# A change to a kernel

A Trainium2 kernel in raw Bass. Each change is traced through the code before it is run; then its result is given, and at the end why.

## The inputs

From the reference program:

~~~python
D_MODEL = 2048
BATCH = 1
SEQ = 256
DEPTH = 1
BRANCH_W = D_MODEL // 2
N_BRANCHES = 3
CONV_A_WIDTH = 31
ATT_PATTERNS = ((128, 1), (512, 4), (2048, 16))
ATT_GROUPS = len(ATT_PATTERNS)
ATT_HEADS = 8
ATT_HEAD_DIM = BRANCH_W // ATT_HEADS
ATT_W = ATT_GROUPS * ATT_HEADS * ATT_HEAD_DIM
ATT_BLOCK = 128
CONV_C_WIDTH = 3
OFF_Q = 2 * BRANCH_W
OFF_K = OFF_Q + ATT_W
OFF_V = OFF_K + ATT_W
OFF_C = OFF_V + ATT_W
OFF_G = OFF_C + 3 * BRANCH_W
N_IN = OFF_G + N_BRANCHES * D_MODEL
MOE_EXPERTS = 64
MOE_TOPK = 8
MOE_GROUPS = 8
MOE_TOPK_GROUPS = 4
MOE_FFN = D_MODEL // 8
MOE_SHARED_FFN = MOE_FFN
MOE_ROUTED_SCALE = 2.5
MOE_BLOCK = 128
LN_EPS = 1e-5
NEG_INF = -1e30
kernel_name = "hybrid_gated_conformer_dilated_shortconv_moe"
_drawn_inputs = setup_inputs
def setup_inputs(seed: int = 0) -> dict:
    key = jax.random.key(seed)
    ks = jax.random.split(key, 21)
    L, D, F = DEPTH, D_MODEL, MOE_FFN
    beta = (8.0 * DEPTH) ** -0.25
    def nrm(k, shape, scale):
        return jax.random.normal(k, shape, jnp.float32) * scale
    return {
        "x": nrm(ks[0], (BATCH, SEQ, D), 1.0),
        "w_in": nrm(ks[1], (L, D, N_IN), D ** -0.5),
        "conv_a_w": nrm(ks[2], (L, CONV_A_WIDTH, BRANCH_W), CONV_A_WIDTH ** -0.5),
        "conv_a_b": nrm(ks[3], (L, BRANCH_W), 0.01),
        "ln_a_g": 1.0 + nrm(ks[4], (L, BRANCH_W), 0.01),
        "ln_a_b": nrm(ks[5], (L, BRANCH_W), 0.01),
        "conv_c_w": nrm(ks[6], (L, CONV_C_WIDTH, BRANCH_W), CONV_C_WIDTH ** -0.5),
        "w_branch": nrm(ks[7], (L, N_BRANCHES, BRANCH_W, D), BRANCH_W ** -0.5),
        "w_out": nrm(ks[8], (L, D, D), D ** -0.5 * beta),
        "ln1_g": 1.0 + nrm(ks[9], (L, D), 0.01),
        "ln1_b": nrm(ks[10], (L, D), 0.01),
        "router_w": nrm(ks[11], (L, D, MOE_EXPERTS), D ** -0.5),
        "router_bias": nrm(ks[12], (L, MOE_EXPERTS), 0.01),
        "w_gate": nrm(ks[13], (L, MOE_EXPERTS, D, F), D ** -0.5),
        "w_up": nrm(ks[14], (L, MOE_EXPERTS, D, F), D ** -0.5),
        "w_down": nrm(ks[15], (L, MOE_EXPERTS, F, D), F ** -0.5 * beta),
        "ws_gate": nrm(ks[16], (L, D, MOE_SHARED_FFN), D ** -0.5),
        "ws_up": nrm(ks[17], (L, D, MOE_SHARED_FFN), D ** -0.5),
        "ws_down": nrm(ks[18], (L, MOE_SHARED_FFN, D), MOE_SHARED_FFN ** -0.5 * beta),
        "ln2_g": 1.0 + nrm(ks[19], (L, D), 0.01),
        "ln2_b": nrm(ks[20], (L, D), 0.01),
    }
def setup_inputs(seed=0):
    import zlib
    import numpy as np
    out = dict(_drawn_inputs(seed))
    spreads = {}
    factors = {'conv_a_b': 3.419, 'ln_a_g': 4.488, 'ln_a_b': 10.77, 'ln2_g': 33.893, 'ln2_b': 33.377}
    for name, (base, spread) in spreads.items():
        noise = np.random.default_rng([zlib.crc32(name.encode()), seed]).standard_normal(out[name].shape)
        drawn = base * np.exp(spread * noise) if base else spread * noise
        out[name] = __import__('jax').numpy.asarray(drawn.astype(out[name].dtype))
    for name, factor in factors.items():
        out[name] = (out[name] * factor).astype(out[name].dtype)
    return out
~~~

## The kernel

This version passes the check below. Parts that the changes do not touch are left out, as marked.

~~~python
from contextlib import ExitStack
import concourse.bass as bass
from concourse import mybir
P = 128
F32 = mybir.dt.float32
F32R = mybir.dt.float32r
I32 = mybir.dt.int32
U32 = mybir.dt.uint32
ACT = mybir.ActivationFunctionType
ALU = mybir.AluOpType
AX_X = mybir.AxisListType.X
KB = 1024
# ... lines 13 to 27 left out
NARROW = 32
RING = 6
class Unit:
    def __init__(self, base, length, i, j, sums_before=0):
        self.n = base + length * i + j
        self.ring = j % 4
        self.bank = j % 2
        self.half = j % 2
        self.more = isinstance(i, int) and 4 <= base + length * i + j < 8
        self.raw = (j // 2) % 2 + (2 if self.more else 0)
        self.raw_count = base // 4 + (length // 4) * i + j // 4
        if isinstance(i, int) and base + length * i + j < 8:
            self.raw_count = 1
        self.bank_count = sums_before // 2 + (length // 2) * i + j // 2
        self.first = isinstance(i, int) and base + length * i + j < 4
        self.first_bank = isinstance(i, int) and base + length * i + j < 2
def build(nc, x, w_in, conv_a_w, conv_a_b, ln_a_g, ln_a_b, conv_c_w, w_branch, w_out, ln1_g, ln1_b,
# ... lines 45 to 47 left out
    TOK = x.shape[1]
    TT = TOK // P
# ... lines 50 to 55 left out
    ATT_W = N_GROUPS_ATT * C
    OFF_Q = 2 * C
    OFF_C = OFF_Q + 3 * ATT_W
    OFF_G = OFF_C + 3 * C
# ... lines 60 to 66 stand in the diff
    BLOCKS = TOK // SLOTS
    MAX_JOBS = TOK * TOPK // SLOTS
    N_PAR = TAPS_A + 3 + TAPS_C
    HALF = HEADS // 2
    assert TT == 2 and KT == 16 and CT == 8 and FT == 2
    ctx = ExitStack()
    with ctx:
# ... lines 74 to 135 left out
        ring = [at(f"ring{r}", [P, 2, 2048], F32, 16 * r) for r in range(RING)]
# ... lines 137 to 168 left out
        extra = at("extra", [P, E], F32, 195.75)
        job_ends = at("job_ends", [P, E], F32, 196)
        over_row = at("over_row", [P, E], F32, 196.25)
# ... lines 172 to 185 left out
        hidden = at("hidden", [P, F], F32, 199.5)
        select = at("select", [P, TT, 4 * SLOTS], F32R, 200.5)
        ht = at("ht", [P, FT, 2 * SLOTS], F32, 202.5)
# ... lines 189 to 192 left out
        before = at("before", [P, P], F32, 205.75)
        ps_proj = [nc.alloc_psum_tensor(f"ps_proj{r}", [P, 512], F32) for r in range(2)]
# ... lines 195 to 213 left out
        quad_banks = [swing[1], ps_proj[0][:, :]] * 4
# ... lines 215 to 250 left out
        s_w = [sem(f"s_w{r}") for r in range(RING)]
        s_jobw = [sem(f"s_jobw{r}") for r in range(RING)]
        s_first_down = [sem(f"s_first_down{j}") for j in range(2)]
        s_first_rows = sem("s_first_rows")
        s_unit, s_select, s_gathered, s_xt, s_wmm, s_slotw, s_sig, s_hidden, s_hturned, s_ht = map(sem, (
            "s_unit", "s_select", "s_gathered", "s_xt", "s_wmm", "s_slotw", "s_sig", "s_hidden", "s_hturned", "s_ht"))
        s_spread, s_spreadt, s_yhi, s_ylo, s_comb, s_acc = map(sem, (
            "s_spread", "s_spreadt", "s_yhi", "s_ylo", "s_comb", "s_acc"))
# ... lines 259 to 271 left out
        for name, n, length in (("qk0", 6, 4), ("v0", 3, 4), ("aval", CT // 4, 4), ("agate", CT // 4, 4),
                                ("qk1", 6, 4), ("v1", 3, 4), ("cc", CT // 4, 4), ("ch", CT // 4, 4),
                                ("cb", CT // 4, 4), ("gb", 3, 24), ("out", KT // 4, 4)):
            segs.append(seg(name, n, length, units, sums_units))
# ... lines 276 to 308 left out
        def tiles(ring, u, tok):
            if tok:
                return ring[:, u.ring, :].rearrange("p (t c) -> p t c", c=512)
            return ring[:, u.ring, :].rearrange("p (t c) -> p t c", t=KT)
        def is_first_unit(u):
            return isinstance(u.n, int) and u.n == 0
        def in_first_pair(u):
            return isinstance(u.n, int) and u.n < 2
# ... lines 317 to 322 left out
        def stream(eng, per_unit, evacuate, after, evicts_first=()):
            prev = None
            for s in segs:
                def body(i, s=s, prev=prev):
                    for j in range(s["len"]):
                        u = unit_of(s, i, j)
                        late = isinstance(i, int) and i == 0 and (s["name"], j) in evicts_first
                        if not late:
                            per_unit(s["name"], i, j, u)
                        if j >= 3:
                            evacuate(s["name"], i, j - 3, unit_of(s, i, j - 3))
                        elif not (isinstance(i, int) and i == 0):
                            jj = s["len"] + j - 3
                            evacuate(s["name"], i - 1, jj, unit_of(s, i - 1, jj))
                        elif prev is not None:
                            jj = prev["len"] + j - 3
                            evacuate(prev["name"], prev["n"] - 1, jj, unit_of(prev, prev["n"] - 1, jj))
                        if late:
                            per_unit(s["name"], i, j, u)
                        after(s["name"], i, j)
                for i in range(s["n"] if s["unroll"] else s["peel"]):
                    body(i)
                if not s["unroll"]:
                    with eng.Fori(s["peel"], s["n"]) as i:
                        body(i)
                prev = s
        LAST_OUT = KT // 4 - 1
# ... lines 350 to 362 stand in the diff
            return 32 * (unit_number(p, j) // RING + 1)
# ... lines 364 to 374 stand in the diff
            body(0, 0)
            body(1, 0)
            shared_down()
            body(2, 1)
            with eng.Fori(3, QUADS - 1) as q:
                body(q, 1)
            body(QUADS - 1, 1)
        def is_first(q):
            return isinstance(q, int) and q == 0
# ... lines 384 to 390 stand in the diff
            return 4 * q if isinstance(q, int) and q < 2 else 4 * q + 4
# ... lines 392 to 398 stand in the diff
            if isinstance(p, int) and p in (4, 5):
                return [(0, 32, 0), (32, 64, 0), (64, WIDE, 0), (WIDE, WIDE + NARROW, 1)]
            return [(0, SLOTS, 0), (SLOTS, 2 * SLOTS, 1)]
        def job_count(eng):
            eng.wait_ge(s_jobs, 1)
            return eng.value_load(jobs[0:1, 0:1], min_val=0, max_val=MAX_JOBS)
        def evacuated(eng, name):
            for r in range(2):
                eng.wait_ge(s_ev[r], at_seg[name]["sums"] // 2)
        def for_more_jobs(eng, n_jobs, job, then=None):
            with eng.If(n_jobs > 0):
                with eng.Fori(0, MAX_JOBS // 2) as i:
                    with eng.If(n_jobs > 2 * i):
# ... lines 412 to 414 left out
        def job_tokens(i):
            return 8 * QUADS + 4 * i
# ... lines 417 to 425 left out
        def _(sp):
            for tt in range(TT):
                sp.dma_start(x_rows[:, tt, :], x2[tt * P:(tt + 1) * P, :]).then_inc(s_x[tt], 16)
            def load_parameters():
                row = 0
                for v, k in ((conv_a_w[0, 0:16], 16), (conv_a_w[0, 16:TAPS_A], TAPS_A - 16), (conv_a_b, 1), (ln_a_g, 1),
                             (ln_a_b, 1), (conv_c_w[0], TAPS_C)):
                    sp.dma_start(par_rows[row:row + k, :], v).then_inc(s_par, 16)
                    row += k
            for s in segs:
                def body(i, s=s):
                    for c in range(s["len"] // 2):
                        u = unit_of(s, i, 2 * c)
                        if is_first_unit(u):
                            whole = raw[u.raw][:, :].rearrange("p (t c) -> p t c", t=KT)
                            for h, landed in enumerate((s_raw_first, s_raw[u.raw])):
                                part = slice(h * (KT // 2), (h + 1) * (KT // 2))
                                sp.dma_start(whole[:, part, :], chunk(s["name"], i, c)[:, part, :]).then_inc(landed, 16)
                            continue
                        if not (u.first or u.more):
                            sp.wait_ge(s_lo, u.n - 2)
                        if by_token(s["name"]):
                            dst = raw[u.raw][:, :].rearrange("p (t c) -> p t c", t=CT)
                        else:
                            dst = raw[u.raw][:, :].rearrange("p (t c) -> p t c", t=KT)
                        sp.dma_start(dst, chunk(s["name"], i, c)).then_inc(s_raw[u.raw], 16)
                for i in range(s["peel"]):
                    body(i)
                if s["name"] == "qk0":
                    load_parameters()
                with sp.Fori(s["peel"], s["n"]) as i:
                    body(i)
            for n, v in enumerate((sh_gate_v, sh_up_v)):
                sp.wait_ge(s_lo, units - 2 + 2 * n)
                for a in range(2):
                    sp.dma_start(ring[n][:, a, :], v[0:1, :, a * 2048:(a + 1) * 2048].rearrange("e p m -> (e p) m")
                                 ).then_inc(s_w[n], 16)
            sp.wait_ge(s_mm, units)
# ... lines 464 to 467 left out
            def load_whole(j, e, r, landed):
                sp.dma_start(ring[r][:, :, :].rearrange("p a m -> p (a m)"),
                             (gate_v, up_v, down_rows_v)[j // 2][bass.ds(e, 1), :, :].rearrange("e p m -> (e p) m")
                             ).then_inc(landed, 16)
            def load_light(p, experts):
# ... lines 473 to 479 stand in the diff
            def load_quad(q, extra):
                if is_first(q):
                    experts = [E - KNOWN + m for m in range(4)]
                else:
                    experts = [sp.value_load(expert_at[0:1, bass.ds(first_place(q) + m, 1)], min_val=0, max_val=E - 1)
                               for m in range(8 if is_light(q) else 4)]
                for k in range(2):
# ... lines 487 to 491 left out
                    for j in range(6):
                        if is_first_pair(p) and j >= 4:
                            continue
                        n = j + 2 if is_first_pair(p) else unit_number(p, j)
# ... lines 496 to 502 stand in the diff
                            sp.dma_start(ring[r][:, a, :], pair_source(j, bass.ds(pair[a], 1)).rearrange("e p m -> (e p) m")
                                         ).then_inc(s_w[r], 16)
                        if isinstance(n, int) and n in (RING - 1, RING + 1):
                            f = n // RING
                            if f == 0:
                                sp.wait_ge(s_shifted[1], 1)
                            else:
                                sp.wait_ge(s_hlo, 2)
                            sp.dma_start(first_downs[f][:, :, :], pair_source(4 + f, bass.ds(E - KNOWN, 2)
                                                                              ).rearrange("e p m -> p e m")
                                         ).then_inc(s_first_down[f], 16)
                if is_first(q):
                    sp.wait_ge(s_perm, 1)
            def load_shared_down():
                sp.wait_ge(s_unit, unit_number(2 * QUAD_SHARED, 0) - RING)
                sp.dma_start(ring[0][:, :, :], sh_down_v[0]).then_inc(s_w[0], 16)
            quads(sp, load_quad, load_shared_down)
            def load_job(i):
# ... lines 521 to 528 stand in the diff
            for tt in range(TT):
                for half in range(2):
                    cols = slice(half * (D // 2), (half + 1) * (D // 2))
                    sp.wait_ge(s_out[tt], half + 1)
                    sp.dma_start(out2[tt * P:(tt + 1) * P, cols], acc[:, tt, cols]).then_inc(s_done, 16)
            sp.wait_ge(s_done, 16 * 4)
        @block.gpsimd
        def _(pool):
# ... lines 537 to 596 left out
            pool.wait_ge(s_comb, 8 * QUADS)
# ... lines 598 to 600 left out
        def _(act):
# ... lines 602 to 606 left out
            def split(name, i, j, u):
# ... lines 608 to 618 left out
                if not u.first:
# ... lines 620 to 622 left out
            def evacuate(name, i, j, u):
                main = ps_proj[u.bank][:, 0:TOK]
                if name in ("qk0", "qk1"):
                    both = q_k[:, bass.ds(i, 1), j, :]
                    act.wait_ge(s_mm, u.n + 1)
                    nc.scalar.activation(both.rearrange("p a c -> p (a c)"), main, ACT.Copy).then_inc(s_main, 1)
# ... lines 629 to 635 left out
                elif name == "aval":
                    dst = a_pad[:, bass.ds(4 * i + j, 1), TAPS_A - 1:].rearrange("p a c -> p (a c)")
                    if j == 0 and isinstance(i, int):
# ... lines 639 to 644 left out
                elif name == "cc":
                    if j < 3 and isinstance(i, int) and i == 0:
                        act.wait_ge(s_conv, CT * (TAPS_A - 1) + j + 1)
                    elif j == 3 and isinstance(i, int) and i == 0:
# ... lines 649 to 692 left out
            def after(name, i, j):
                first = isinstance(i, int) and i == 0
                if name in ("aval", "cc"):
                    attend(int(name == "cc"), 4 * i + j)
                if name in ("agate", "ch") and first:
                    attend(int(name == "ch"), 8 + j)
                if not first and j == 0 and name == "ch":
                    act.wait_ge(s_acent, 1)
                    nc.scalar.activation(a_sq[:, :, :], branch[:, 0, :, :], ACT.Square).then_inc(s_asq, 1)
                if not first and j == 0 and name == "cb":
                    act.wait_ge(s_avar, 1)
                    nc.scalar.activation(a_rstd[:, :], a_mean[:, :], ACT.Sqrt).then_inc(s_astd, 1)
                if not first and j >= 2 and name == "cb":
# ... lines 706 to 710 left out
                if name == "gb" and j == 3:
                    if first:
# ... lines 713 to 715 left out
                if name == "out" and first and j == 1:
                    for c in range(3):
                        round_merged(c)
                if name == "out" and first and j == 3:
# ... lines 720 to 749 left out
                                 ACT.Sigmoid).then_inc(s_score, 1)
            round_rows(1)
            def take_gathered(q, first, banks):
                for t in range(first, first + 4):
# ... lines 754 to 761 stand in the diff
                    act.wait_ge(s_hidden, p)
                nc.scalar.activation(gate_sig[:, :], ps_proj[k][:, 0:F], ACT.Silu).then_inc(s_sig, 1)
            def take_hidden(p):
                act.wait_ge(s_hturned, p + 1)
                nc.scalar.activation(ht[:, :, :], swing[0][:, 0:F].rearrange("p (f c) -> p f c", f=FT),
                                     ACT.Copy).then_inc(s_ht, 1)
            def take_spread(n):
                act.wait_ge(s_spread, n + 1)
                nc.scalar.activation(spread_t[:, :, :], swing[int(is_first(n))].rearrange("p (k c) -> p k c", k=2),
                                     ACT.Copy).then_inc(s_spreadt, 1)
            def take_rows(p, y, extra):
                if is_first_pair(p):
                    act.wait_ge(s_first_rows, 1)
                else:
                    act.wait_ge(s_unit, units_with_rows(p))
                if isinstance(p, int) and p == 1:
# ... lines 778 to 781 left out
            for tt in range(TT):
                act.wait_ge(s_unit if tt else s_shgu, tt + 1)
# ... lines 784 to 786 left out
            for f in range(FT):
                nc.scalar.activation(sh_ht[f][:, :], swing[0][:, f * TOK:(f + 1) * TOK], ACT.Copy).then_inc(s_shht, 1)
            take_gathered(0, 4, first_banks)
            for tt in range(TT):
# ... lines 791 to 804 stand in the diff
                take_gathered(q + 1, 0, quad_banks)
                take_hidden(2 * q + 1)
                take_gathered(q + 1, 4, quad_banks)
                take_rows(2 * q + 1, 1, extra)
            quads(act, quad, lambda: None)
            n_jobs = job_count(act)
            def job_spread(i, bank):
                act.wait_ge(s_spread, QUADS + i + 1)
                nc.scalar.activation(spread_t[:, 0, :], bank[:, 0:TOK], ACT.Copy).then_inc(s_spreadt, 1)
            for c in range(4):
                if c < 3:
                    act.wait_ge(s_rowchunk, c + 1)
                else:
                    act.wait_ge(s_unit, units_with_rows(PAIRS - 1))
                nc.scalar.activation(y_hi[0][:, c * 512:(c + 1) * 512], y_bank[c], ACT.Copy).then_inc(s_yhic, 1)
            def one_job(i):
                for t in range(4):
                    act.wait_ge(s_gathered, job_tokens(i) + t + 1)
# ... lines 823 to 831 stand in the diff
            for_more_jobs(act, n_jobs, one_job)
            act.wait_ge(s_eps, 1)
            for tt in range(TT):
                act.wait_ge(s_mean, 1)
# ... lines 836 to 841 left out
        def _(dve):
# ... lines 843 to 875 left out
            def evacuate(name, i, j, u):
# ... lines 877 to 885 left out
                if name in ("qk0", "qk1"):
                    both = q_k[:, bass.ds(i, 1), j, :].rearrange("p a c -> p (a c)")
                    dve.wait_ge(s_main, mains(name, i, j))
                    nc.vector.tensor_tensor(both, rest, both, ALU.add).then_inc(s_ev[u.bank], 1)
# ... lines 890 to 893 left out
                elif name == "agate":
                    n = 4 * i + j
                    if not (isinstance(n, int) and n < 2):
# ... lines 897 to 904 left out
                elif name == "ch":
                    n = 4 * i + j
                    if j == 0 and isinstance(i, int):
# ... lines 908 to 925 left out
                elif name == "cb":
                    n = 4 * i + j
                    if j == 0 and isinstance(i, int):
                        dve.wait_ge(s_att, 4 * HALF)
                    elif not (isinstance(n, int) and n < 2):
# ... lines 931 to 1003 left out
            def after(name, i, j):
                first = isinstance(i, int) and i == 0
                if name == "qk0" and isinstance(i, int) and i == 1 and j == 3:
# ... lines 1007 to 1013 left out
                if name in ("agate", "ch") and first and j == 0:
                    softmax(int(name == "ch"), HALF - 1)
                if name == "qk1" and (j == 3 or not first):
                    conv_tap(4 * i + j - 3, first)
                if name == "v1" and first and j < 3:
                    conv_tap(21 + j, False)
                if name == "v1" and not first and j < 2:
                    conv_tap(24 + 2 * (i - 1) + j, False)
                if name == "cc" and first and j < 3:
                    conv_tap(28 + j, False)
                if first and j == 3 and name == "cc":
# ... lines 1025 to 1027 left out
                if not first and j == 1 and name == "ch":
# ... lines 1029 to 1031 left out
                if first and j == 3 and name == "ch":
# ... lines 1033 to 1038 left out
                if first and j == 3 and name == "cb":
# ... lines 1040 to 1042 left out
                if not first and j == 0 and name == "cb":
# ... lines 1044 to 1053 left out
                if name == "out" and first and j == 1:
                    for c in range(3):
                        merged_rest(c)
                if name == "out" and first and j == 3:
# ... lines 1058 to 1136 left out
            def places_of_experts():
                dve.wait_ge(s_counted, 1)
                dve.wait_ge(s_table, 8)
                step(nc.vector.scalar_tensor_tensor(out=order_key[:, :], in0=count_of[:, :], scalar=float(E),
# ... lines 1141 to 1153 left out
            def place_tables():
                dve.wait_ge(s_placed, 1)
                n = TT * E
                nc.vector.tensor_copy(expert_at[:, :], ps_proj[1][:, 2 * n:2 * n + E]).then_inc(s_perm, 1)
                batch((nc.vector.tensor_copy(slot_of[:, :, :], ps_proj[1][:, 0:n].rearrange("p (a e) -> p a e", a=TT)),
                       nc.vector.tensor_copy(weight[:, :, :], ps_proj[1][:, n:2 * n].rearrange("p (a e) -> p a e", a=TT)),
# ... lines 1160 to 1166 stand in the diff
                dve.wait_ge(s_perm, 2)
                step(nc.vector.tensor_scalar(extra[:, :], count_of[:, :], 0.0, None, ALU.is_gt))
                for b in range(1, BLOCKS):
                    step(nc.vector.tensor_scalar(over_row[:, :], count_of[:, :], float(b * SLOTS), None, ALU.is_gt))
                    step(nc.vector.tensor_tensor(extra[:, :], extra[:, :], over_row[:, :], ALU.add))
                step(nc.vector.tensor_tensor_scan(job_ends[:, :], ones[:, 0:E], extra[:, :], 0.0, ALU.mult, ALU.add))
            def job_tables():
# ... lines 1174 to 1177 left out
                step(nc.vector.tensor_tensor(job_table[:, :, :], job_table[:, :, :],
                                             extra[:, :].unsqueeze(1).to_broadcast([P, MAX_JOBS, E]), ALU.mult))
                step(nc.vector.tensor_reduce(job_n[:, 1, :], job_table[:, :, :], AX_X, ALU.add))
                step(nc.vector.tensor_scalar(job_expert[:, :], job_n[:, 0, :], float(E - 1), None, ALU.min))
                step(nc.vector.tensor_tensor(job_n[:, 1, :], numbers, job_n[:, 1, :], ALU.subtract))
                step(nc.vector.tensor_scalar(job_n[:, 1, :], job_n[:, 1, :], 2.0, 2.0, ALU.mult, ALU.add))
# ... lines 1184 to 1190 stand in the diff
                step(nc.vector.tensor_scalar(job_n[:, 0, :], job_n[:, 0, :], float(E), float(TOK), ALU.is_ge, ALU.mult))
                step(nc.vector.tensor_tensor(job_first[:, :], job_n[:, 1, :], job_n[:, 0, :], ALU.max))
                nc.vector.tensor_copy(jobs[:, :], job_ends[:, E - 1:E]).then_inc(s_jobs, 1)
            def select_quad(q, turned):
# ... lines 1195 to 1197 left out
                places = bass.ds(E - KNOWN if is_first(q) else first_place(q), n)
                w = weight[:, :, places]
                nc.vector.tensor_copy(quad_w[:, :, 0, 0:n], w).then_inc(s_select, 1)
                for tt in range(TT):
                    if is_mixed(q):
                        blocks = select[:, tt, :].rearrange("p (k s) -> p k s", k=2)
                        for begin, wide, place in ((0, WIDE, 12), (WIDE, NARROW, 14)):
# ... lines 1205 to 1231 left out
            def product(p, k):
                dve.wait_ge(s_sig, p + 1)
                if not (isinstance(p, int) and p == 0):
                    dve.wait_ge(s_hturned, p)
                nc.vector.scalar_tensor_tensor(out=hidden[:, :], in0=ps_proj[k][:, F:2 * F], scalar=slot_w[:, k:k + 1],
                                               in1=gate_sig[:, :], op0=ALU.mult, op1=ALU.mult).then_inc(s_hidden, 1)
# ... lines 1238 to 1243 left out
            def add_up(n, tt, banks):
                for c in range(4):
                    u = n + 4 * tt + c
                    dve.wait_ge(s_comb, u + 1)
                    cols = acc[:, tt, c * 512:(c + 1) * 512]
                    nc.vector.tensor_tensor(cols, banks[4 * tt + c], cols, ALU.add).then_inc(s_acc, 1)
            def select_job(i):
                dve.wait_ge(s_spread, QUADS + i)
                for a in range(2):
                    e = dve.value_load(job_expert[0:1, bass.ds(2 * i + a, 1)], min_val=0, max_val=E - 1)
                    first = dve.value_load(job_first[0:1, bass.ds(2 * i + a, 1)], min_val=0, max_val=TOK)
                    for tt in range(TT):
                        nc.vector.tensor_scalar(select[:, tt, a * SLOTS:(a + 1) * SLOTS],
                                                iota_slot[:, bass.ds(first, SLOTS)],
# ... lines 1258 to 1272 left out
            def add_shared():
                dve.wait_ge(s_acc, 8 * (QUAD_SHARED - 1))
                for n in range(8):
                    if n < 7:
                        dve.wait_ge(s_shd, n + 1)
                    else:
                        dve.wait_ge(s_unit, unit_number(2 * QUAD_SHARED, 0))
# ... lines 1280 to 1282 left out
            def quad(q, extra):
                dve.wait_ge(s_slotw, weighted(q))
                product(2 * q, 0)
                if is_first(q):
                    place_tables()
                else:
                    dve.wait_ge(s_scaled, 2)
                    if not (isinstance(q, int) and q == 1):
                        dve.wait_ge(s_acc, 8 * (q - 1))
                    add_up(8 * (q - 1), 0, rows_banks)
                    add_up(8 * (q - 1), 1, rows_banks)
                if not is_last(q):
                    select_quad(q + 1, True)
                if is_first(q):
                    count_jobs()
                take_rows(2 * q, int(is_last(q)))
                if is_first(q):
# ... lines 1300 to 1309 stand in the diff
            quads(dve, quad, add_shared)
            n_jobs = job_count(dve)
            nc.vector.memset(eps, LN_EPS).then_inc(s_eps, 1)
            for c in range(4):
                dve.wait_ge(s_yhic, c + 1)
                cols = slice(c * 512, (c + 1) * 512)
                nc.vector.tensor_tensor(y_lo[0][:, cols], y_bank[c], y_hi[0][:, cols].bitcast(F32),
                                        ALU.subtract).then_inc(s_yloc, 1)
            dve.wait_ge(s_acc, 8 * QUADS)
            for tt in range(TT):
                for c in range(4):
                    n = 4 * tt + c
                    cols = acc[:, tt, c * 512:(c + 1) * 512]
                    dve.wait_ge(s_comb, 8 * QUADS + n + 1)
                    nc.vector.tensor_tensor_reduce(cols, last_bank[n % 4], cols, 1.0, 0.0, ALU.add, ALU.add,
                                                   chunk_sum[:, tt, c:c + 1]).then_inc(s_acc, 1)
            def one_job(i):
                select_job(i)
                dve.wait_ge(s_wmm, QUADS + i + 1)
# ... lines 1329 to 1332 left out
                dve.wait_ge(s_slotw, weighted(QUADS - 1) + 2 * i + 2)
                product(PAIRS + i, 0)
                for half in range(2):
                    dve.wait_ge(s_yhi, 2 * (PAIRS + i - 1) + half + 1)
# ... lines 1337 to 1339 left out
                dve.wait_ge(s_acc, 8 * (QUADS + i + 1))
                for tt in range(TT):
                    add_up(8 * (QUADS + i + 1), tt, job_banks)
                dve.wait_ge(s_acc, 8 * (QUADS + i + 2))
# ... lines 1344 to 1349 left out
            dve.wait_ge(s_acc, 8 * (QUADS + 1))
# ... lines 1351 to 1365 left out
        def _(pe):
# ... lines 1367 to 1542 left out
            for s in segs:
# ... lines 1544 to 1556 left out
                if not s["unroll"]:
                    with pe.Fori(s["peel"], s["n"]) as i:
# ... lines 1559 to 1588 left out
            def shared_in(n, tt):
                w = ring[n][:, :, :].rearrange("p a m -> p (a m)")
# ... lines 1591 to 1599 left out
            pe.wait_ge(s_w[0], 32)
# ... lines 1601 to 1604 left out
            shared_in(0, 1).then_inc(s_unit, 1)
# ... lines 1606 to 1613 left out
            pe.wait_ge(s_w[1], 32)
            shared_in(1, 0).then_inc(s_shgu, 1)
            shared_in(1, 1).then_inc(s_unit, 1)
            def gather_part(q, first, n, banks):
                for t in range(first, first + n):
# ... lines 1619 to 1638 left out
            for f in range(FT):
# ... lines 1640 to 1659 left out
            def shared_down():
                pe.wait_ge(s_w[0], 32 * RING + 16)
                pe.wait_ge(s_xt, 8 * (QUAD_SHARED + 1))
                pe.wait_ge(s_hidden, 2 * QUAD_SHARED)
                for n in range(8):
# ... lines 1665 to 1670 left out
                    for f in range(FT):
                        ins = pe.matmul(shared_bank[n], sh_ht[f][:, tt * P:(tt + 1) * P], ring[0][:, f, cols],
                                        start=(f == 0), stop=(f == FT - 1))
                    ins.then_inc(s_shd if n < 7 else s_unit, 1)
# ... lines 1675 to 1691 stand in the diff
                for j in (2 * m, 2 * m + 1):
                    pe.wait_ge(s_w[unit_slot(p, j)], whole_loads(p, j))
                    both.append(ring[unit_slot(p, j)][:, :, :].rearrange("p a m -> p (a m)"))
                return both
# ... lines 1696 to 1703 stand in the diff
                    for begin, end, a in parts_of(p):
                        ins = pe.matmul(ps_proj[k][begin:end, m * F:(m + 1) * F],
                                        xt[:, t, 2 * k * SLOTS + begin:2 * k * SLOTS + end],
                                        w[a][:, t * F:(t + 1) * F], start=(t == 0), stop=(t == KT - 1))
                ins.then_inc(s_unit, 2)
            def gate_and_up(p, k):
                if in_halves(p):
                    for j in range(4):
                        gate_up(p, j, k, wait_for_halves(p, j))
                else:
                    for m in range(2):
                        gate_up_whole(p, m, k, wait_for_whole(p, m))
            def gate_up(p, j, k, w):
                for t in range(KT // 2):
                    for begin, end, a in parts_of(p):
                        ins = pe.matmul(ps_proj[k][begin:end, j // 2 * F:(j // 2 + 1) * F],
                                        xt[:, j % 2 * (KT // 2) + t, 2 * k * SLOTS + begin:2 * k * SLOTS + end],
                                        w[a][:, t * F:(t + 1) * F], start=(j % 2 == 0 and t == 0),
                                        stop=(j % 2 == 1 and t == KT // 2 - 1))
# ... lines 1723 to 1730 stand in the diff
            def turn_select(k, tt, bank):
                return pe.transpose(bank[:, k * TOK + tt * P:k * TOK + (tt + 1) * P],
                                    select[:, tt, k * P:(k + 1) * P].bitcast(F32), ident[:, :])
            def turn_selects(bank):
# ... lines 1735 to 1738 left out
            def rows_free(p, more=False):
                pe.wait_ge(s_ht, p + 1)
                if not is_first_pair(p):
                    pe.wait_ge(s_yhi, 2 * (p - more))
                    pe.wait_ge(s_ylo, 2 * (p - more))
            def down_whole(p, w):
                for c in range(4):
                    for f in range(FT):
                        for begin, end, a in parts_of(p):
                            ins = pe.matmul(y_bank[c][begin:end, :], ht[:, f, begin:end],
                                            w[a][:, f * D + c * 512:f * D + (c + 1) * 512], start=(f == 0), stop=(f == FT - 1))
                ins.then_inc(s_unit, 2)
            def down(p):
                rows_free(p)
                if in_halves(p):
                    for j in (4, 5):
                        down_half(p, j, wait_for_halves(p, j))
                else:
                    down_whole(p, wait_for_whole(p, 2))
            def down_half(p, j, w, by_chunk=False):
                f = j - 4
                for c in range(4):
                    for begin, end, a in parts_of(p):
                        ins = pe.matmul(y_bank[c][begin:end, :], ht[:, f, begin:end],
                                        w[a][:, c * 512:(c + 1) * 512], start=(f == 0), stop=(f == FT - 1))
                    if by_chunk and j == 5 and c < 3:
                        ins.then_inc(s_rowchunk, 1)
                if not is_first_pair(p):
                    ins.then_inc(s_unit, 2 if is_light_pair(p) else 1)
                elif j == 5:
                    ins.then_inc(s_first_rows, 1)
            def combine(n, tt, parts, banks):
                for c in range(4):
                    u = n + 4 * tt + c
                    if 4 * tt + c >= 2:
                        pe.wait_ge(s_acc, u - 1)
# ... lines 1775 to 1782 left out
            def quad(q, extra):
                p = 2 * q
                pe.wait_ge(s_xt, 8 * (q + 1))
                if extra:
                    pe.wait_ge(s_shacc, 8)
                if not is_first(q):
                    pe.wait_ge(s_hidden, p - 1)
                gate_and_up(p, 0)
                if not is_first(q):
# ... lines 1792 to 1795 left out
                if is_first(q):
# ... lines 1797 to 1799 left out
                turn_hidden(p)
                if not is_first(q):
# ... lines 1802 to 1804 left out
                down(p)
                p = 2 * q + 1
                if is_first(q):
                    pe.wait_ge(s_perm, 2)
                else:
# ... lines 1810 to 1826 stand in the diff
                if is_first(q):
                    pe.wait_ge(s_spreadt, 1)
                gather_part(q + 1, 0, 4, quad_banks)
                pe.wait_ge(s_spreadt, q + 1)
                turn_hidden(p)
                gather_part(q + 1, 4, 4, quad_banks)
# ... lines 1833 to 1837 left out
            pe.wait_ge(s_acc, 8 * QUADS)
            for tt in range(TT):
                for c in range(4):
                    n = 4 * tt + c
                    pe.wait_ge(s_yloc, c + 1)
                    if n >= 4:
                        pe.wait_ge(s_acc, 8 * QUADS + n - 3)
# ... lines 1845 to 1848 left out
            def one_job(i):
                p = PAIRS + i
                pe.wait_ge(s_acc, 8 * (QUADS + i + 1))
# ... lines 1852 to 1869 left out
                pe.wait_ge(s_hidden, p)
                for m in range(2):
                    gate_up_whole(p, m, 0, wait_for_job(i, m))
                pe.wait_ge(s_slotw, weighted(QUADS - 1) + 2 * i + 2)
                turn_hidden(p)
# ... lines 1875 to 1878 left out
                pe.wait_ge(s_spreadt, QUADS + i + 1)
                for tt in range(TT):
                    combine(8 * (QUADS + i + 1), tt, [(0, 0)], job_banks)
# ... lines 1882 to 1885 left out
def kernel(**inputs):
# ... lines 1887 to 1892 left out
    for name in _INS:
        a = _np.ascontiguousarray(inputs[name])
        arrays[f"in_{name}_dram"] = a
        args.append(nc.dram_tensor(f"in_{name}_dram", a.shape, _mybir.dt.from_np(a.dtype), kind="ExternalInput").ap())
    for i, (shape, dtype) in enumerate(_OUTS):
        dt = _mybir.dt.from_np(_np.dtype(dtype))
        args.append(nc.dram_tensor(f"out_{i}_dram", shape, dt, kind="ExternalOutput").ap())
# ... lines 1900 to 1903 left out
~~~

## The check

Each version is built for the chip and then run in the instruction-level simulator with its race detector on. The run must end, and the outputs must be finite and agree with the reference within bounds. A version can fail by a data race, a semaphore race, a deadlock, NaN or inf, wrong values, a read of memory that it has not written, or a refusal by the build. The simulator fills memory that was never written with NaN and refuses most reads of bytes that still belong to an earlier tile.

## Change 1, to the kernel above

~~~diff
--- before.py
+++ after.py
@@ -60,7 +60,7 @@
     E = w_gate.shape[1]
     F = w_gate.shape[3]
     FT = F // P
-    QUADS = E // 4 - 1
+    QUADS = E // 4 - 2
     ALPHA = float((2.0 * DEPTH) ** 0.25)
     SCALE = float(P) ** -0.5
     MASKED = NEG / SCALE
@@ -350,13 +350,15 @@
         PAIRS = 2 * QUADS
         QUAD_SHARED = 2
         def is_light_pair(p):
-            return isinstance(p, int) and p in (2, 3)
+            return isinstance(p, int) and p in (2, 3, PAIRS - 2, PAIRS - 1)
         def in_halves(p):
-            return isinstance(p, int) and p < 4
+            return isinstance(p, int) and (p < 4 or PAIRS - 2 <= p < PAIRS)
         def unit_number(p, j):
             if is_light_pair(p):
-                return 12 * (p - 1) + 2 * j
+                return 12 * (p - 1) + 2 * j if p < 4 else 6 * (PAIRS - 2) + 13 + 12 * (p - PAIRS + 2) + 2 * j
             return 6 * p + j + (0 if in_halves(p) else 13)
+        def job_unit(i, j):
+            return 6 * (PAIRS + 2 + i) + 13 + j
         def unit_slot(p, j):
             return (j if in_halves(p) else j + 1) % RING
         def half_loads(p, j):
@@ -364,11 +366,15 @@
         def whole_loads(p, j):
             return 112 + 16 * (p + 2 + (j + 1) // RING)
         def units_with_rows(p):
-            return 12 * p if is_light_pair(p) else unit_number(p, 5) + 1
-        def light_slot(j, g):
-            return (2 * j + g) % RING
+            return unit_number(p, 6) if is_light_pair(p) else unit_number(p, 5) + 1
+        def light_slot(p, j, g):
+            return (unit_number(p, j) + g) % RING
         def light_loads(p, j, g):
-            return 2 * (p - 1) + (2 * j + g) // RING + 1
+            n = unit_number(p, j) + g
+            if p < 4:
+                return 32 * (n // RING + 1)
+            first = unit_number(PAIRS - 2, 0)
+            return whole_loads(PAIRS - 3, (n % RING - 1) % RING) + 32 * ((n - first) // RING + 1)
         def is_first_pair(p):
             return isinstance(p, int) and p == 0
         def quads(eng, body, shared_down):
@@ -384,7 +390,7 @@
         def is_last(q):
             return isinstance(q, int) and q == QUADS - 1
         def is_light(q):
-            return isinstance(q, int) and q == 1
+            return isinstance(q, int) and q in (1, QUADS - 1)
         def is_mixed(q):
             return isinstance(q, int) and q == 2
         def first_place(q):
@@ -392,7 +398,7 @@
         def selected(q):
             return 4 * q if isinstance(q, int) and q < 3 else 4 * q + 2
         def weighted(q):
-            return 4 * (q + 1) if is_first(q) else 4 * q + 8
+            return 4 * (q + 1) if is_first(q) else 4 * q + (12 if is_last(q) else 8)
         def parts_of(p):
             if is_light_pair(p):
                 return [(NARROW * a, NARROW * (a + 1), a) for a in range(4)]
@@ -473,7 +479,7 @@
                 for j in range(6):
                     for g in range(2):
                         sp.wait_ge(s_unit, unit_number(p, j) + g - RING + 1)
-                        r = light_slot(j, g)
+                        r = light_slot(p, j, g)
                         for a in range(2):
                             sp.dma_start(ring[r][:, a, :], pair_source(j, bass.ds(experts[2 * g + a], 1)
                                                                        ).rearrange("e p m -> (e p) m")).then_inc(s_w[r], 16)
@@ -496,7 +502,7 @@
                         if not (isinstance(n, int) and n < RING):
                             sp.wait_ge(s_unit, n - RING + 1)
                         r = j + 2 if is_first_pair(p) else unit_slot(p, j)
-                        if not (in_halves(p) or isinstance(p, int) and p == PAIRS - 1 and j >= 4):
+                        if not in_halves(p):
                             load_whole(j, pair[j % 2], r, s_w[r])
                             continue
                         for a in range(2):
@@ -521,8 +527,8 @@
                 at_place = [sp.value_load(job_expert[0:1, bass.ds(2 * i + a, 1)], min_val=0, max_val=E - 1) for a in range(2)]
                 e = [sp.value_load(expert_at[0:1, bass.ds(at_place[a], 1)], min_val=0, max_val=E - 1) for a in range(2)]
                 for j in range(6):
-                    sp.wait_ge(s_unit, unit_number(PAIRS + i, j) - RING + 1)
-                    r = unit_slot(PAIRS + i, j)
+                    sp.wait_ge(s_unit, job_unit(i, j) - RING + 1)
+                    r = (j + 1) % RING
                     load_whole(j, e[j % 2], r, s_jobw[r])
             n_jobs = job_count(sp)
             for_more_jobs(sp, n_jobs, load_job)
@@ -754,8 +760,8 @@
                     act.wait_ge(s_gathered, 8 * q + t + 1)
                     nc.scalar.activation(xt[:, 2 * t:2 * t + 2, :].rearrange("p a c -> p (a c)"), banks[t],
                                          ACT.Copy).then_inc(s_xt, 1)
-            def silu(p, k, extra):
-                act.wait_ge(s_unit, RING if is_first_pair(p) else unit_number(p, 4))
+            def silu(p, k, silu_units):
+                act.wait_ge(s_unit, RING if is_first_pair(p) else silu_units)
                 if is_first_pair(p):
                     act.wait_ge(s_order, 2)
                 else:
@@ -791,14 +797,14 @@
                 act.wait_ge(s_tokturn, 4 * (tt + 1))
                 nc.scalar.activation(acc[:, tt, :], acc[:, tt, :], ACT.Copy, scale=ALPHA).then_inc(s_scaled, 1)
             def quad(q, extra):
-                silu(2 * q, 0, extra)
+                silu(2 * q, 0, unit_number(2 * q, 4))
                 if is_first(q):
                     take_spread(q)
                 take_hidden(2 * q)
                 if not is_first(q):
                     take_spread(q)
                 take_rows(2 * q, int(is_last(q)), extra)
-                silu(2 * q + 1, 1, extra)
+                silu(2 * q + 1, 1, unit_number(2 * q + 1, 4))
                 if is_last(q):
                     take_hidden(2 * q + 1)
                     return
@@ -823,9 +829,9 @@
                     nc.scalar.activation(xt[:, 4 * t:4 * t + 4, 0:2 * SLOTS], swing[t % 2].rearrange("p (a c) -> p a c", a=4),
                                          ACT.Copy).then_inc(s_xt, 1)
                 job_spread(i, swing[1])
-                silu(PAIRS + i, 0, 1)
+                silu(PAIRS + i, 0, job_unit(i, 4))
                 take_hidden(PAIRS + i)
-                act.wait_ge(s_unit, units_with_rows(PAIRS + i))
+                act.wait_ge(s_unit, job_unit(i, 6))
                 for half in range(2):
                     nc.scalar.activation(y_hi[0][:, half * 1024:(half + 1) * 1024], y_half[half][:, :],
                                          ACT.Copy).then_inc(s_yhi, 1)
@@ -1160,7 +1166,8 @@
                        nc.vector.memset(over_row[:, :], float(SLOTS))))
                 batch((nc.vector.memset(over_row[:, 4:12], float(NARROW)),
                        nc.vector.memset(over_row[:, 12:14], float(WIDE)),
-                       nc.vector.memset(over_row[:, 14:16], float(NARROW))))
+                       nc.vector.memset(over_row[:, 14:16], float(NARROW)),
+                       nc.vector.memset(over_row[:, E - 8:E], float(NARROW))))
                 nc.vector.tensor_tensor(count_of[:, :], ps_proj[1][:, 2 * n + E:2 * n + 2 * E], over_row[:, :],
                                         ALU.subtract).then_inc(s_perm, 1)
             def count_jobs():
@@ -1184,7 +1191,7 @@
                 at_place, room = job_n[:, 0, :], job_n[:, 1, :]
                 step(nc.vector.scalar_tensor_tensor(out=room, in0=at_place, scalar=16.0, in1=room,
                                                     op0=ALU.is_ge, op1=ALU.add))
-                for first, more in ((4, 1.0), (12, -2.0), (14, 2.0)):
+                for first, more in ((4, 1.0), (12, -2.0), (14, 2.0), (E - 8, 1.0)):
                     step(nc.vector.tensor_scalar(over_row[:, 0:MAX_JOBS], at_place, float(first), more, ALU.is_ge, ALU.mult))
                     step(nc.vector.tensor_tensor(room, room, over_row[:, 0:MAX_JOBS], ALU.subtract))
                 step(nc.vector.tensor_scalar(room, room, float(NARROW), float(TOK - NARROW), ALU.mult, ALU.min))
@@ -1300,10 +1307,10 @@
                     job_tables()
                 if is_last(q):
                     dve.wait_ge(s_acc, 8 * q)
-                    add_up(8 * q, 0, quad_banks)
+                    for tt in range(TT):
+                        add_up(8 * q, tt, quad_banks)
                 product(2 * q + 1, 1)
                 if is_last(q):
-                    add_up(8 * q, 1, quad_banks)
                     return
                 weights_of_slots(q + 1, swing[0])
                 take_rows(2 * q + 1, 1)
@@ -1675,17 +1682,13 @@
             def wait_for_halves(p, j):
                 if is_light_pair(p):
                     for g in range(2):
-                        pe.wait_ge(s_w[light_slot(j, g)], 32 * light_loads(p, j, g))
-                    return [ring[light_slot(j, a // 2)][:, a % 2, :] for a in range(4)]
+                        pe.wait_ge(s_w[light_slot(p, j, g)], light_loads(p, j, g))
+                    return [ring[light_slot(p, j, a // 2)][:, a % 2, :] for a in range(4)]
                 if is_first_pair(p) and j >= 4:
                     pe.wait_ge(s_first_down[j - 4], 16)
                     return [first_downs[j - 4][:, a, :] for a in range(2)]
                 slot = j + 2 if is_first_pair(p) else unit_slot(p, j)
                 pe.wait_ge(s_w[slot], 32 if is_first_pair(p) else half_loads(p, j))
-                return [ring[slot][:, a, :] for a in range(2)]
-            def wait_for_last(j):
-                slot = unit_slot(PAIRS - 1, j)
-                pe.wait_ge(s_w[slot], whole_loads(PAIRS - 1, j) + 16)
                 return [ring[slot][:, a, :] for a in range(2)]
             def wait_for_whole(p, m):
                 both = []
@@ -1696,8 +1699,8 @@
             def wait_for_job(i, m):
                 both = []
                 for j in (2 * m, 2 * m + 1):
-                    pe.wait_ge(s_jobw[unit_slot(PAIRS + i, j)], 16 * (i + 1))
-                    both.append(ring[unit_slot(PAIRS + i, j)][:, :, :].rearrange("p a m -> p (a m)"))
+                    pe.wait_ge(s_jobw[(j + 1) % RING], 16 * (i + 1))
+                    both.append(ring[(j + 1) % RING][:, :, :].rearrange("p a m -> p (a m)"))
                 return both
             def gate_up_whole(p, m, k, w):
                 for t in range(KT):
@@ -1723,8 +1726,7 @@
                 ins.then_inc(s_unit, 2 if is_light_pair(p) else 1)
             def turn_hidden(p):
                 pe.wait_ge(s_hidden, p + 1)
-                contiguous = in_halves(p) or isinstance(p, int) and p == PAIRS - 1
-                by_feature = hidden[:, :].rearrange("p (f c) -> p f c" if contiguous else "p (c f) -> p f c", f=FT)
+                by_feature = hidden[:, :].rearrange("p (f c) -> p f c" if in_halves(p) else "p (c f) -> p f c", f=FT)
                 for f in range(FT):
                     ins = pe.transpose(swing[0][:, f * P:(f + 1) * P], by_feature[:, f, :], ident[:, :])
                 ins.then_inc(s_hturned, 1)
@@ -1810,17 +1812,19 @@
                     pe.wait_ge(s_hidden, p - 1)
                     pe.wait_ge(s_acc, 8 * q)
                 if is_last(q):
-                    gate_up_whole(p, 0, 1, wait_for_whole(p, 0))
+                    for j in (0, 1):
+                        gate_up(p, j, 1, wait_for_halves(p, j))
                     pe.wait_ge(s_spreadt, q + 1)
                     pe.wait_ge(s_yhi, 2 * p)
                     pe.wait_ge(s_ylo, 2 * p)
                     combine(8 * q, 0, [(0, 1)], quad_banks)
-                    gate_up_whole(p, 1, 1, wait_for_whole(p, 1))
+                    gate_up(p, 2, 1, wait_for_halves(p, 2))
                     combine(8 * q, 1, [(0, 1)], quad_banks)
+                    gate_up(p, 3, 1, wait_for_halves(p, 3))
                     turn_hidden(p)
                     rows_free(p)
                     for j in (4, 5):
-                        down_half(p, j, wait_for_last(j), True)
+                        down_half(p, j, wait_for_halves(p, j), True)
                     return
                 gate_and_up(p, 1)
                 pe.wait_ge(s_select, selected(q + 2))
~~~

### Trace

1. The hunks, in order.
   - `QUADS = E // 4 - 2`: with E = 64 this goes from 15 to 14, so `PAIRS` goes from 30 to 28.
   - `is_light_pair`, `in_halves`, `unit_number`, new `job_unit`: pairs 26 and 27 become light. This touches counts on `s_unit`.
   - `units_with_rows`: counts on `s_unit`; `light_slot`, `light_loads`: ring slot and `s_w` counts.
   - `is_light`: q = 13 joins q = 1. `weighted`: the last quad adds 12 instead of 8, on `s_slotw`.
   - SP: `light_slot(p, j, g)`, the half-load condition, and the job ring slots with `s_jobw`.
   - ACT: `silu` takes its unit count as an argument, and the jobs use `job_unit`.
   - DVE: one more `memset` of `over_row[:, E - 8:E]`, one more step in the room table, and both `add_up` calls of the last quad placed before the product.
   - PE: light waits, `wait_for_last` removed, job slots, `turn_hidden` layout, and the last quad by halves.

2. Do all experts get a place? q0 has 4, q1 has 8, q2 to q12 have 44 and q13 has 8, which sums to 64. `first_place(13)` = 4·13 + 4 = 56 = E − 8, which agrees with the new memset and with the threshold `(E - 8, 1.0)`.

3. Unit numbers. Pair 25 ends at 6·25 + 13 + 5 = 168. Pair 26 starts at 6·26 + 13 = 169 and its last j is 179, covering 179 and 180. Pair 27 starts at 181, and `unit_number(27, 6)` = 193. `job_unit(0, 0)` = 6·30 + 13 = 193. For p = 2, `unit_number(2, 6)` = 24, the old 12·p, and for p = 3 it is 36. These agree.

4. Ring slots and `s_w`. 169 % 6 = 1 and 193 % 6 = 1, so the job slot `(j + 1) % RING` follows on. Slot 1 holds six loads of 32 for units 0 to 35 (192), then 22 whole loads of 16 for pairs 4 to 25, giving 544. `whole_loads(25, 0)` = 112 + 16·27 = 544. Unit 169 then waits for 544 + 32 = 576, and unit 175 for 608. Slot 0 also has the 16 of the shared down weights: `whole_loads(25, 5)` = 560, and unit 174 waits for 592. The early light pairs: unit 12 gives 32·3 = 96, the same as the old 32·(2 + 1). These close.

5. SP reuse of slot 1 for unit 169: `sp.wait_ge(s_unit, 169 + 0 - 6 + 1)` = 164. The slot was last read by unit 163 (pair 25, j = 0), and `gate_up_whole` increments by 2 after both of its units, reaching 165. The reload is ordered behind that read.

6. Which trips see the quad as light? The driver is unchanged: `body(0, 0)`, `body(1, 0)`, `shared_down()`, `body(2, 1)`, `with eng.Fori(3, QUADS - 1) as q: body(q, 1)`, `body(QUADS - 1, 1)`. The loop covers q = 3 to 12 with a register q, and q = 13 after it is a Python int. Both `is_light` and `is_last` begin with `isinstance(q, int)`. Inside the loop, `is_light(q + 1)` is therefore False on every trip, trip 12 included, where q + 1 is 13.

7. What does trip 12 prepare for quad 13? DVE's quad body calls `select_quad(q + 1, True)` and, near its end, `weights_of_slots(q + 1, swing[0])`. PE calls `gather_part(q + 1, ...)`. All of the preparation for the last quad is emitted in the loop body with a symbolic index. For the early light quad the preparation came from `body(0, 0)`, where q + 1 = 1 is an int. The last quad lacks that.

8. Does this only change values, or also counts? The passing count is `weighted(q)` = 4q + 8 for every q after the first: 4 after quad 0's weights, 12 after quad 1's (8 more, a light quad), 16 after quad 2's, then 4 per trip. The body of `weights_of_slots` is left out, but a loop body emits the same increments on every trip. The old constants for q = 4 to 13, each prepared in a register trip and waited for by the next, fix that at 4. The old last quad, 14, waited for 64 = 4·14 + 8, also prepared in a loop trip with 4.

9. The run with real numbers after the change. Quad 3's weights come from `body(2, 1)`, with q + 1 = 3 as an int and not light: `s_slotw` = 20. Trips q = 3 to 12 add 4 each, ten times, giving 60 when the loop ends. The last body begins with `dve.wait_ge(s_slotw, weighted(q))`, and `weighted(13)` is now 4·13 + 12 = 64. Four increments are missing.

10. Can anything supply the missing four later? DVE is standing on this wait as the first line of its last quad. The last quad returns before `weights_of_slots`, so it has no later call that could help. Job weights, counted from `weighted(QUADS - 1) + 2 * i + 2`, come after the quads. If another engine posted part of `s_slotw`, it would need the weights or products of quad 13 to be prepared first, and the printed preparation all lies in the non-light trip 12. The wait stays at 60 against 64.

11. What follows on the other engines? PE can do the gate and up projections of pair 26, but `turn_hidden(26)` needs `s_hidden` ≥ 27, and that increment is in `product(26, 0)`, behind DVE's wait. ACT's `take_hidden(26)` needs `s_hturned` ≥ 27 from PE. SP, at the end, needs `s_out[tt]`, which lies after the quads. Everything stops, and no output DMA is issued.

12. Had the wait passed, would values be right? By `parts_of`, a light pair reads four blocks of `NARROW` columns, with experts 0 to 3 in pair 26 and 4 to 7 in pair 27. Trip 12 selects in the non-light form, with blocks of `SLOTS` columns instead. The rows would meet the wrong experts' weights. That fault is real, but the outputs that would show it lie behind the stop. `selected` is unaffected: 4q + 2 assumes 4 per quad in the loop, and the loop still posts 4.

13. Remaining places. The new memset writes `over_row` columns 56 to 63, disjoint from 4:16 in the same batch, with the whole-row memset in the previous batch, before `count_of` reads it. Moving `add_up(8 * q, 1, ...)` before `product(2 * q + 1, 1)`: PE issues combine 1 after `gate_up` j = 2, and that needs no product of pair 27, so no cycle arises there. PE's `gate_up(p, 3, 1, ...)` adds 2 to `s_unit`, reaching 189 = `unit_number(27, 4)`, as `silu` waits. In `turn_hidden`, `in_halves` covers pairs 26 and 27 and matches the half-row loads. All of these close.

14. Weighing. Ring, unit and load counts agree. The one certain fault on every schedule is the loop trip that prepares quad 13 as an ordinary quad: `s_slotw` ends at 60 while DVE waits for 64. The wrong selection layout would show in the outputs only afterwards. The forecast is a hang at the start of DVE's last quad.

Verdict before the run: it deadlocks (chance of passing: 3 in 100).

### Result

The version deadlocked.

~~~text
DeadlockException: Deadlock detected!
simulate(): machine quiescent with 9 timeline(s) still parked — deadlock:
  Core 0: DVE waits for an instruction of its own.
  The program has branches, so an instruction said to be still to come may never run.
  Core 0: DVE is stuck at I-4776 (EventSemaphore, just before kernel.py:1243): s_slotw (Sem201) is 60 and must be >= 64. DVE I-4971 (TensorReduce, kernel.py:1339) would add 1, but comes 88 instructions after this wait, on the same engine; 1 more instruction would add to it.
  Core 0: PL is stuck at I-1529 (DMACopy, kernel.py:604): s_comb (Sem210) is 96 and must be >= 112. PE I-12566 (Matmult, kernel.py:1780) would add 1, but comes 4 instructions after I-12562, where PE is stuck; 31 more instructions would add to it.
  Core 0: PE is stuck at I-12562 (EventSemaphore, just before kernel.py:1780): s_slotw (Sem201) is 60 and must be >= 64. DVE I-4971 (TensorReduce, kernel.py:1339) would add 1, but comes 88 instructions after I-4776, where DVE is stuck; 1 more instruction would add to it.
  Core 0: ACT is stuck at I-2649 (Activation, kernel.py:772): s_hturned (Sem204) is 26 and must be >= 27. PE I-12583 (Matmult, kernel.py:1731) would add 1, but comes 18 instructions after I-12562, where PE is stuck; 2 more instructions would add to it.
  Core 0: SP is stuck at I-13265 (FusedReg
~~~

## Trying a fix

Steps 6 to 10 found this. `s_slotw` is 60 and must be >= 64 for DVE at I-4776 and PE at I-12562. Trip 12 of `eng.Fori(3, QUADS - 1)` prepares quad 13 with a register index, so `is_light(q + 1)` is False. Quad 12's body needs an int index.

~~~diff
--- before.py
+++ after.py
@@ -383,6 +383,7 @@
             shared_down()
             body(2, 1)
-            with eng.Fori(3, QUADS - 1) as q:
+            with eng.Fori(3, QUADS - 2) as q:
                 body(q, 1)
+            body(QUADS - 2, 1)
             body(QUADS - 1, 1)
         def is_first(q):
~~~

The loop now ends after quad 11 with `s_slotw` at 56 = `weighted(12)`. The body of quad 12 prepares quad 13 in light form and adds 8, giving 64, and the selection gets its blocks of `NARROW`. `selected(14)` = 58 still closes if a light selection adds 4, as `selected(2)` - `selected(1)` says. The risk is a left-out line that fits only quad 1, or a late wait in the last quad. Chance of passing: 80 in 100.

The patched version passed the check.

The run confirms that all waits close once quad 12 has its own body, and that the outputs agree with the reference; the patched version was not run on a chip. The patch cures the fault: quad 13 is prepared in light form, so selection and weights change along with the count. It gives up no part of the change, only one loop trip, now unrolled. The increments of 8 and 4 were read from constants, as their bodies are left out.

## Why change 1 failed

The rule that decides the case is in the code: `is_light` begins with `isinstance(q, int)`, so a light quad must be prepared by a body whose own q is an int. Before the change the only light quad was 1, prepared by `body(0, 0)`, and the last quad was an ordinary one, which a loop trip prepares rightly.

A chip would hang too: the Trainium skill's page on debugging hangs names unsatisfiable semaphore waits as a cause.

The trace in hindsight. The forecast was right. Steps 6 to 9 decided it, and their sum is the message's. Step 11 is incomplete on PE: it names `turn_hidden(26)`, but PE stopped earlier, at its own `s_slotw` wait before a combine matmul, in left-out lines. Its ACT claim, `s_hturned` ≥ 27, matches. Step 8 inferred 4 increments per trip from old constants because the body is left out, and step 10 reasoned about other posters; the result bears out both. Step 12's second fault, the non-light selection, did not get to show in the outputs; its shapes rest partly on left-out lines, and the patched version removes it by making q + 1 an int. Step 13 found no cycle in the moved `add_up` calls, and the patched version passes with them in place.

To carry over. When a special case tested with `isinstance(q, int)` is added for the last iteration, check that the iteration which prepares it is also unrolled, and sum the loop's semaphore increments against the new wait constant.
